# A change to a kernel

A Trainium2 kernel in raw Bass. Each change is traced through the code before it is run; then its result is given, and at the end why.

## The inputs

From the reference program:

~~~python
D_MODEL = 1024
BATCH = 1
SEQ = 512
DEPTH = 1
GLA_HEADS = 4
GLA_DK = 64
GLA_DV = 128
GLA_LOWRANK = 16
GLA_GATE_NORM = 16.0
GLA_CHUNK = 64
SWA_HEADS = 8
SWA_KV_HEADS = 2
SWA_HD = 64
WINDOW = 128
ROPE_THETA = 500000.0
ROPE_DIMS = SWA_HD // 4
N_GROUPS = 4
EXPERTS_PER_GROUP = 8
TOP_K_IN_GROUP = 2
D_EXPERT = 256
EPS = 1e-6
GLA_WIDTH = GLA_HEADS * GLA_DV
SWA_WIDTH = SWA_HEADS * SWA_HD
MIX_WIDTH = GLA_WIDTH + SWA_WIDTH
IN_SIZES = (GLA_HEADS * GLA_DK,
            GLA_HEADS * GLA_DK,
            GLA_WIDTH,
            GLA_WIDTH,
            GLA_LOWRANK,
            SWA_WIDTH,
            SWA_KV_HEADS * SWA_HD,
            SWA_KV_HEADS * SWA_HD)
IN_WIDTH = sum(IN_SIZES)
kernel_name = "hymba_gla_swa_sink_hier_moe_adaln"
_drawn_inputs = setup_inputs
def setup_inputs(seed: int = 0) -> dict:
    key = jax.random.key(seed)
    ks = jax.random.split(key, 24)
    D, L = D_MODEL, DEPTH
    nrm = lambda k, shape, s: jax.random.normal(k, shape, jnp.float32) * s
    return {
        "x": nrm(ks[0], (BATCH, SEQ, D), 1.0),
        "c": nrm(ks[1], (BATCH, D), 1.0),
        "positions": (jnp.arange(SEQ, dtype=jnp.int32)[None, :]
                      + jax.random.randint(ks[2], (BATCH, 1), 0, 1024, dtype=jnp.int32)),
        "ada_w": nrm(ks[3], (L, D, 6 * D), D ** -0.5),
        "ada_b": nrm(ks[4], (L, 6 * D), 0.02),
        "norm_mix_g": 1.0 + nrm(ks[5], (L, D), 0.02),
        "w_in": nrm(ks[6], (L, D, IN_WIDTH), D ** -0.5),
        "gla_w_a2": nrm(ks[7], (L, GLA_LOWRANK, GLA_HEADS * GLA_DK), GLA_LOWRANK ** -0.5),
        "gla_b_a2": nrm(ks[8], (L, GLA_HEADS * GLA_DK), 0.02),
        "gla_norm_g": 1.0 + nrm(ks[9], (L, GLA_HEADS, GLA_DV), 0.02),
        "swa_sinks": nrm(ks[10], (L, SWA_HEADS), 0.5),
        "w_out": nrm(ks[11], (L, MIX_WIDTH, D), MIX_WIDTH ** -0.5),
        "norm_ffn_g": 1.0 + nrm(ks[12], (L, D), 0.02),
        "w_grp": nrm(ks[13], (L, D, N_GROUPS), D ** -0.5),
        "b_grp": nrm(ks[14], (L, N_GROUPS), 0.01),
        "w_exp": nrm(ks[15], (L, D, N_GROUPS * EXPERTS_PER_GROUP), D ** -0.5),
        "b_exp": nrm(ks[16], (L, N_GROUPS * EXPERTS_PER_GROUP), 0.01),
        "w_gate": nrm(ks[17], (L, N_GROUPS, EXPERTS_PER_GROUP, D, D_EXPERT), D ** -0.5),
        "w_up": nrm(ks[18], (L, N_GROUPS, EXPERTS_PER_GROUP, D, D_EXPERT), D ** -0.5),
        "w_down": nrm(ks[19], (L, N_GROUPS, EXPERTS_PER_GROUP, D_EXPERT, D), D_EXPERT ** -0.5),
        "final_norm_g": 1.0 + nrm(ks[20], (D,), 0.02),
    }
def setup_inputs(seed=0):
    import zlib
    import numpy as np
    out = dict(_drawn_inputs(seed))
    spreads = {}
    factors = {'gla_b_a2': 5.789,
     'gla_norm_g': 7.24,
     'swa_sinks': 17.935,
     'b_grp': 20.055,
     'b_exp': 20.404,
     'final_norm_g': 9.08,
     'norm_ffn_g': 4.301}
    for name, (base, spread) in spreads.items():
        noise = np.random.default_rng([zlib.crc32(name.encode()), seed]).standard_normal(out[name].shape)
        drawn = base * np.exp(spread * noise) if base else spread * noise
        out[name] = __import__('jax').numpy.asarray(drawn.astype(out[name].dtype))
    for name, factor in factors.items():
        out[name] = (out[name] * factor).astype(out[name].dtype)
    return out
~~~

## The kernel

This version passes the check below. Parts that the changes do not touch are left out, as marked.

~~~python
from contextlib import ExitStack
import numpy as np
import concourse.bass as bass
from concourse import mybir
P = 128
SEQ, D = 512, 1024
NB = SEQ // P
KD = D // P
GH, DK, DV, RANK = 4, 64, 128, 16
CHUNK = 64
SH, SKV, HD = 8, 2, 64
ROPE = HD // 4
# ... lines 13 to 15 left out
NE = NG * EPG
F = 256
FC = F // P
# ... lines 19 to 26 left out
NCH = len(CHUNKS)
PARTS = [1, 0, 2, 4, 3, 5]
# ... lines 29 to 41 stand in the diff
AX = mybir.AxisListType.X
def _projected(n, first, second, mods=()):
    last = n + 1 == NB
    return ([first, ("gla_decay", n), ("probs_turn", n), second, *mods, ("gla_operands", n)] +
            ([] if last else [("attn_turn", n + 1)]) + [("attn_value", n), ("gla_scores", n)] +
# ... lines 47 to 62 left out
     ("norm2", 3), ("router", 2), ("places", 1), ("h_turn", 3), ("router", 3), ("places", 2), ("places", 3)]
)
# ... lines 65 to 71 stand in the diff
                 final_norm_g, out):
    h_rows = nc.dram_tensor("h_rows", [2 * SEQ, D], F32, kind="Internal").ap()
    y_rows = nc.dram_tensor("y_rows", [2 * SEQ, D], F32, kind="Internal").ap()
    table = nc.dram_tensor("pair_table", [ROWS * NE, 1], I32, kind="Internal").ap()
    with ExitStack() as ctx:
        def sb(name, shape, dt=F32):
            return ctx.enter_context(nc.sbuf_tensor(name, shape, dt))
        def sem(name):
            return ctx.enter_context(nc.semaphore(name))
# ... lines 81 to 124 left out
        gt_f = sb("gt_f", [P, D])
        gla_g = sb("gla_g", [P, GH * DV])
        sqT = sb("sqT", [P, 4, P])
        skT = sb("skT", [P, SKV, NB, P])
# ... lines 129 to 134 stand in the diff
        r16 = sb("r16", [P, P])
        ind16 = sb("ind16", [P, 2])
        blockm = sb("blockm", [P, P])
        band = sb("band", [P, 2 * P])
        ones = sb("ones", [P, P])
# ... lines 140 to 152 left out
        ps = [ctx.enter_context(nc.psum_tensor(f"ps{i}", [P, 512], F32)) for i in range(8)]
# ... lines 154 to 171 left out
        turn_ready, turn_free, ang_ready, trig_ready = (
            sem(n) for n in ('turn_ready', 'turn_free', 'ang_ready', 'trig_ready'))
# ... lines 174 to 200 left out
            sem(n) for n in ('h_turned', 'h_col'))
        logits_ready, logits_read, pairs_marked, places_ready = (
# ... lines 203 to 232 stand in the diff
            sem(n) for n in ('y_in3', 'y1_added', 'y2_added', 'y_squared'))
        y_mean, y_rstd, ynorm, out_done = (
# ... lines 235 to 240 left out
        gate_v = w_gate.rearrange("l g e (p k) f -> (l g e) p (k f)", k=KD)
        up_v = w_up.rearrange("l g e (p k) f -> (l g e) p (k f)", k=KD)
        down_v = w_down.rearrange("l g e (k p) d -> (l g e) p k d", p=P)
        SLOT = 2 * KD * F + FC * D
        slot = [ring[:, i * SLOT:(i + 1) * SLOT] for i in range(3)] + [wide[:, 0:SLOT]]
        wg_sb = [t[:, 0:KD * F].rearrange("p (k f) -> p k f", k=KD) for t in slot]
        wu_sb = [t[:, KD * F:2 * KD * F].rearrange("p (k f) -> p k f", k=KD) for t in slot]
        wd_sb = [t[:, 2 * KD * F:SLOT].rearrange("p (k d) -> p k d", k=FC) for t in slot]
# ... lines 249 to 255 stand in the diff
        rt = hreg[:, 3 * D:4 * D]
        mixT = [ring[:, at_c[0] + i * D:at_c[0] + (i + 1) * D].rearrange("p (k t) -> p k t", k=KD) for i in range(2)]
        sq2t = ring[:, at_c[0] + 2 * D:at_c[0] + 3 * D]
# ... lines 259 to 264 left out
        eidx = sb("eidx", [P, NE])
        gkey = sb("gkey", [P, NG])
# ... lines 267 to 285 stand in the diff
        y_sb = [[ring[:, (2 * b + r) * D:(2 * b + r + 1) * D] for r in range(2)] for b in range(NB)]
        x_in = [x_in0, x_in1, x_in2, x_in3]
# ... lines 288 to 293 left out
        def bank_of(stage):
            return stage[2] if stage[0:2] == ("proj", 0) else TURN[stage] % 2
# ... lines 296 to 300 left out
        def _(sp):
# ... lines 302 to 341 left out
            def expert(e, u):
                gates(e, u)
                sp.dma_start(wd_sb[u], down_v[e]).then_inc(wd_sem[u], 16)
# ... lines 345 to 356 left out
            sp.wait_ge(out_proj_done, 2 * NB)
            sp.wait_ge(squares2, 2 * NB)
# ... lines 359 to 367 stand in the diff
                    e = SLOTS * j + u
                    sp.wait_ge(e_gate_up, SLOTS * (j - 1) + u + 1)
                    gates(e, u)
                    sp.wait_ge(e_down, SLOTS * (j - 1) + u + 1)
# ... lines 372 to 392 stand in the diff
            for b in range(NB):
                for r in range(2):
                    sp.dma_start(y_sb[b][r], y_rows[r * SEQ + b * P:r * SEQ + (b + 1) * P, :])\
                        .then_inc(y_in[r][b], 16)
            for b in range(NB):
                for i in range(2):
                    cols = slice(512 * i, 512 * (i + 1))
                    sp.wait_ge(ynorm, 2 * b + i + 1)
                    sp.dma_start(out_v[b][:, cols], xres[:, b, cols]).then_inc(out_done, 16)
            sp.wait_ge(out_done, 16 * 2 * NB)
        @block.gpsimd
        def _(pool):
            n_const = [0]
            def made(ins, wait=True):
                n_const[0] += 1
                ins.then_inc(consts, 1)
                if wait:
                    pool.wait_ge(consts, n_const[0])
# ... lines 411 to 434 left out
            made(pool.affine_select(out=band[:, 0:P], in_=band[:, 0:P], compare_op=ALU.is_ge, fill=-BIG, base=-1,
                                    pattern=[[1, P]], channel_multiplier=-1))
            made(pool.affine_select(out=band[:, P:2 * P], in_=band[:, P:2 * P], compare_op=ALU.is_ge, fill=-BIG,
                                    base=0, pattern=[[-1, P]], channel_multiplier=1))
            imp = dict(allow_small_or_imprecise_dtypes=True)
# ... lines 440 to 446 stand in the diff
                pool.wait_ge(ready, n)
                pool.tensor_tensor(rstd[:, o:o + i], ssq[:, o:o + i], halfm[:, 0:i], ALU.pow).then_inc(done, 1)
# ... lines 449 to 452 left out
            pool.dma_start(table.rearrange("(p a n) o -> p a (n o)", p=P, a=2),
                           padt.unsqueeze(1).broadcast_to([P, 2, ROWS * NE // P // 2])).then_inc(table_out, 16)
            for st in MIXER_ORDER:
# ... lines 456 to 459 left out
                elif st[0] == "places":
                    b = st[1]
                    pool.wait_ge(slot_ready, b + 1)
                    if b == 0:
                        pool.wait_ge(table_out, 16)
                    for i in (b, NB + b):
                        pool.indirect_dma_start(
                            out=table, out_offset=bass.IndirectOffsetOnAxis(ap=slot_i[:, i:i + 1], axis=0),
# ... lines 468 to 540 stand in the diff
        def _(act):
            act.wait_ge(c_in, 16)
# ... lines 543 to 575 left out
            for st in MIXER_ORDER:
                kind = st[0]
                if kind in ("proj", "mod"):
                    r = TURN[st]
                    act.wait_ge(turn_ready, r + 1)
                    if kind == "proj":
# ... lines 582 to 584 left out
                        act.activation(proj[:, st[2], lo:hi], ps[bank_of(st)][:, 0:hi - lo], ACT.Copy)\
                            .then_inc(turn_free, 1)
                    else:
                        i = st[1]
                        part, cols = PARTS[i // 2], slice((i % 2) * PC, (i % 2 + 1) * PC)
# ... lines 590 to 596 stand in the diff
                elif kind == "decay_logit":
                    act.wait_ge(logit_ready, 1)
                    act.activation(loga[:, 0:2, :], ps[2][:, :].rearrange("p (b n) -> p b n", b=2), ACT.Copy)\
# ... lines 600 to 674 left out
                elif kind == "h_turn":
                    b = st[1]
                    for i in range(2):
                        act.wait_ge(h_turned, 2 * b + i + 1)
                        act.activation(hcT[:, 4 * i:4 * i + 4, :], ps[i][:, :].rearrange("p (k t) -> p k t", k=4),
                                       ACT.Copy).then_inc(h_col, 1)
# ... lines 681 to 686 left out
            act.wait_ge(router_step, 1)
# ... lines 688 to 722 stand in the diff
                for i in range(2):
                    cols = slice(512 * i, 512 * (i + 1))
                    act.wait_ge(y2_added, 2 * b + i + 1)
                    act.activation(y_sb[b][0][:, cols], xres[:, b, cols], ACT.Square, scale=D ** -0.5,
                                   accum_out=ssq[:, 8 + 4 * i + b:9 + 4 * i + b]).then_inc(y_squared, 1)
        @block.vector
        def _(dve):
            links = [0]
            def link(ins):
                links[0] += 1
                ins.then_inc(chain, 1)
                dve.wait_ge(chain, links[0])
# ... lines 735 to 816 left out
            for st in MIXER_ORDER:
# ... lines 818 to 989 left out
                elif kind == "gla_output":
# ... lines 991 to 993 left out
                    for h in range(GH):
                        dve.scalar_tensor_tensor(out=state[0:CHUNK, h, :], in0=state[CHUNK:P, h, :],
                                                 scalar=dec[CHUNK:P, 2 * h + 1:2 * h + 2], in1=kv[CHUNK:P, h, :],
                                                 op0=ALU.mult, op1=ALU.add).then_inc(gla_state, 1)
# ... lines 998 to 1002 left out
                    dve.tensor_tensor(proj[:, n, CV:CG].rearrange("p (h v) -> p h v", h=GH),
                                      ps[2][:, :].rearrange("p (h v) -> p h v", h=GH),
                                      rstd[:, 4:8].unsqueeze(2).broadcast_to([P, GH, DV]), ALU.mult)\
                                          .then_inc(gla_normed, 1)
            dve.tensor_tensor(eg, lg[:, :, 0:NG], gmax.unsqueeze(2).broadcast_to([P, NB, NG]), ALU.subtract)\
# ... lines 1008 to 1072 stand in the diff
                for i in range(2):
                    cols = slice(512 * i, 512 * (i + 1))
                    dve.scalar_tensor_tensor(out=y1[:, cols], in0=y1[:, cols], scalar=topw[:, 0, b:b + 1],
                                             in1=xres[:, b, cols], op0=ALU.mult, op1=ALU.add).then_inc(y1_added, 1)
                for i in range(2):
                    cols = slice(512 * i, 512 * (i + 1))
# ... lines 1079 to 1081 left out
                    dve.scalar_tensor_tensor(out=xres[:, b, cols], in0=y2[:, cols], scalar=topw[:, 1, b:b + 1],
                                             in1=y1[:, cols], op0=ALU.mult, op1=ALU.add).then_inc(y2_added, 1)
            def finish(b):
                dve.wait_ge(y_squared, 2 * b + 2)
                dve.scalar_tensor_tensor(out=ssq[:, 8 + b:9 + b], in0=ssq[:, 8 + b:9 + b], scalar=EPS,
                                         in1=ssq[:, 12 + b:13 + b], op0=ALU.add, op1=ALU.add).then_inc(y_mean, 1)
# ... lines 1088 to 1100 left out
        def _(pe):
# ... lines 1102 to 1141 left out
            for st in MIXER_ORDER:
# ... lines 1143 to 1313 left out
                elif kind == "places":
# ... lines 1315 to 1323 left out
                    pe.matmul(here, ustrict[:, :], cnt[:, b, :], start=b == 0, stop=True).then_inc(places_ready, 1)
                    if b == NB - 1:
                        pe.wait_ge(slot_ready, b)
                        for a in range(NB):
# ... lines 1328 to 1375 stand in the diff
            group(0, first=True)
# ... lines 1377 to 1396 stand in the diff
def kernel(**inputs):
# ... lines 1398 to 1409 left out
~~~

## The check

Each version is built for the chip and then run in the instruction-level simulator with its race detector on. The run must end, and the outputs must be finite and agree with the reference within bounds. A version can fail by a data race, a semaphore race, a deadlock, NaN or inf, wrong values, a read of memory that it has not written, or a refusal by the build. The simulator fills memory that was never written with NaN and refuses most reads of bytes that still belong to an earlier tile.

## Change 1, to the kernel above

~~~diff
--- before.py
+++ after.py
@@ -29,13 +29,14 @@
 PC = 512
 NPC = 2 * len(PARTS)
 KH = KD // 2
-CAP = 96
-EXTRA = -(-SEQ // CAP) - 1
-ROWS = (EXTRA + 1) * CAP
+TILE = 64
+DEEP = SEQ // TILE - 1
+ROWS = SEQ
+XT = 2 * SEQ // TILE - 1
 PAD = 8192
 BIG = 1.0e30
 SLOTS = 4
-AHEAD = 3
+NP = NE // 2
 F32, I32, U32 = mybir.dt.float32, mybir.dt.int32, mybir.dt.uint32
 ALU = mybir.AluOpType
 ACT = mybir.ActivationFunctionType
@@ -65,7 +66,7 @@
 FIRST = [0, 2, 1, 3] + list(range(4, NPC))
 X_BANK = [4, 5, 6, 3, 4, 5, 6, 4]
 SMALL = 16 * 9
-CONSTS = 38
+CONSTS = 39
 TURN = {s: n for n, s in enumerate(s for s in MIXER_ORDER if s[0] in ("proj", "mod"))}
 def layer_kernel(nc, x, c, positions, ada_w, ada_b, norm_mix_g, w_in, gla_w_a2, gla_b_a2, gla_norm_g,
                  swa_sinks, w_out, norm_ffn_g, w_grp, b_grp, w_exp, b_exp, w_gate, w_up, w_down,
@@ -129,6 +130,7 @@
         lowT = sb("lowT", [32, SEQ])
         wa2 = sb("wa2", [RANK + 1, GH * DK])
         fin_g = amp_f
+        gt_fh = gt_f[:, 0:D // 2]
         ident = sb("ident", [P, P])
         causal = sb("causal", [P, P])
         u16 = sb("u16", [P, P])
@@ -203,30 +205,26 @@
             sem(n) for n in ('logits_ready', 'logits_read', 'pairs_marked', 'places_ready'))
         slot_ready, router_step, router_exps, table_set = (
             sem(n) for n in ('slot_ready', 'router_step', 'router_exps', 'table_set'))
-        table_out, ids_out, tab_in = (
-            sem(n) for n in ('table_out', 'ids_out', 'tab_in'))
+        table_out, ids_out, tab_in, extra_ready = (
+            sem(n) for n in ('table_out', 'ids_out', 'tab_in', 'extra_ready'))
         w_in0, w_in1, w_in2, w_in3 = (
             sem(n) for n in ('w_in0', 'w_in1', 'w_in2', 'w_in3'))
         wd_in0, wd_in1, wd_in2, wd_in3 = (
             sem(n) for n in ('wd_in0', 'wd_in1', 'wd_in2', 'wd_in3'))
-        hg_init, idx_ready, pair_ready, dma_let = (
-            sem(n) for n in ('hg_init', 'idx_ready', 'pair_ready', 'dma_let'))
-        gath0, gath1, gath2, gath3 = (
-            sem(n) for n in ('gath0', 'gath1', 'gath2', 'gath3'))
+        hg_init, ids_ready, idx_ready, pair_ready = (
+            sem(n) for n in ('hg_init', 'ids_ready', 'idx_ready', 'pair_ready'))
+        dma_let, gath0, gath1 = (
+            sem(n) for n in ('dma_let', 'gath0', 'gath1'))
         scat0, scat1, scat2, scat3 = (
             sem(n) for n in ('scat0', 'scat1', 'scat2', 'scat3'))
         e_turned, e_tokens_dve, e_tokens_act, e_gate_up = (
             sem(n) for n in ('e_turned', 'e_tokens_dve', 'e_tokens_act', 'e_gate_up'))
-        e_silu, e_act, e_down, e_out = (
-            sem(n) for n in ('e_silu', 'e_act', 'e_down', 'e_out'))
-        ov_w, ov_idx, ov_gath = (
-            sem(n) for n in ('ov_w', 'ov_idx', 'ov_gath'))
-        ov_turned, ov_copied, ov_gate_up, ov_silu = (
-            sem(n) for n in ('ov_turned', 'ov_copied', 'ov_gate_up', 'ov_silu'))
-        ov_act, ov_down, ov_out, ov_scat = (
-            sem(n) for n in ('ov_act', 'ov_down', 'ov_out', 'ov_scat'))
-        ov_free, ov_done = (
-            sem(n) for n in ('ov_free', 'ov_done'))
+        e_silu, e_act, e_act_turned, e_act_copied = (
+            sem(n) for n in ('e_silu', 'e_act', 'e_act_turned', 'e_act_copied'))
+        e_down, e_out = (
+            sem(n) for n in ('e_down', 'e_out'))
+        ov_ids, ov_idx, ov_free, ov_done = (
+            sem(n) for n in ('ov_ids', 'ov_idx', 'ov_free', 'ov_done'))
         fg_in, y_in0, y_in1, y_in2 = (
             sem(n) for n in ('fg_in', 'y_in0', 'y_in1', 'y_in2'))
         y_in3, y1_added, y2_added, y_squared = (
@@ -249,7 +247,8 @@
         w_sem = [w_in0, w_in1, w_in2, w_in3]
         wd_sem = [wd_in0, wd_in1, wd_in2, wd_in3]
         h_stored = [h_st0, h_st1, h_st2, h_st3]
-        gath = [gath0, gath1, gath2, gath3]
+        gath = [gath0, gath1]
+        y_halves = y_rows.rearrange("r (a d) -> (r a) d", a=2)
         scat = [scat0, scat1, scat2, scat3]
         hb = hreg[:, 0:2 * D].rearrange("p (a d) -> p a d", a=2)
         hcT = hreg[:, 2 * D:3 * D].rearrange("p (k t) -> p k t", k=KD)
@@ -267,19 +266,30 @@
         ekey = sb("ekey", [P, NE])
         slot_i = sb("slot_i", [P, 2 * NB], I32)
         pair_i = sb("pair_i", [P, 2 * NB], I32)
-        steps = sb("steps", [P, EXTRA])
-        extra_i = sb("extra_i", [P, 1], I32)
-        ids = rt[0:CAP, 704:704 + NE].bitcast(I32)
-        now = rt[0:CAP, 800:808].bitcast(I32).rearrange("p (u a) -> p u a", u=4)
+        halves = sb("halves", [P, 1])
+        nths = rt[:, 924:924 + XT]
+        depths = rt[:, 940:940 + DEEP]
+        extra_i = rt[:, 948:949].bitcast(I32)
+        xtile_i = rt[:, 950:950 + 2 * XT].bitcast(I32).rearrange("p (a n) -> p a n", a=2)
+        ids = rt[:, 640:640 + NE].bitcast(I32)
+        scat_ids = rt[:, 672:672 + NE].bitcast(I32)
+        gath_ids = rt[:, 704:704 + NP].bitcast(I32)
+        now = rt[:, 720:726].bitcast(I32)
+        xids = rt[:, 726:728].bitcast(I32)
+        xrun = rt[:, 736:736 + 4 * NE].rearrange("p (a n) -> p a n", a=4)
+        xcol = rt[:, 864:864 + 4 * XT].rearrange("p (a n) -> p a n", a=4)
         EOFF = [0]
         def take(n):
             EOFF[0] += n
             return pflat[:, EOFF[0] - n:EOFF[0]]
-        hg = [take(D)[0:CAP, :] for i in range(4)]
-        heT = [take(KD * CAP).rearrange("p (k t) -> p k t", k=KD) for i in range(2)]
-        eo = [take(D)[0:CAP, :] for i in range(2)]
-        sg = [take(FC * CAP) for i in range(2)]
-        eact = [take(FC * CAP).rearrange("p (c t) -> p c t", c=FC) for i in range(2)]
+        hg = [take(D) for i in range(2)]
+        heT = [take(KD * P).rearrange("p (k t) -> p k t", k=KD) for i in range(2)]
+        eo = [take(D // 2) for i in range(SLOTS)]
+        sg = [take(F)[TILE:P, :] for i in range(2)]
+        eact = [take(F)[0:TILE, :] for i in range(2)]
+        eactT = [take(FC * TILE).rearrange("p (c t) -> p c t", c=FC) for i in range(2)]
+        xmask = take(XT * NE).rearrange("p (t n) -> p t n", t=XT)
+        xdeep = take(DEEP * NE).rearrange("p (n m) -> p n m", n=NE)
         assert EOFF[0] <= NB * WIN
         padt = shared(1, 2048, ROWS * NE // P // 2).bitcast(I32)
         mo_t = shared(0, 3 * D, D)
@@ -359,9 +369,10 @@
             sp.wait_ge(x1_done, 2 * NB)
             expert(2, 2)
             sp.wait_ge(ids_out, 16 * 2 * NB)
-            sp.dma_start(ids, table[0:CAP * NE, :].rearrange("(q e) o -> q (e o)", e=NE))\
-                .then_inc(tab_in, 16)
-            sp.wait_ge(gath[2], 16)
+            for a in range(2):
+                sp.dma_start(ids[a * TILE:(a + 1) * TILE, :],
+                             table[0:TILE * NE, :].rearrange("(q e) o -> q (e o)", e=NE)).then_inc(tab_in, 16)
+            sp.wait_ge(gath[1], 16)
             expert(3, 3)
             def refill(j):
                 for u in range(SLOTS):
@@ -372,21 +383,25 @@
                     sp.dma_start(wd_sb[u], down_v[e]).then_inc(wd_sem[u], 16)
             with sp.Fori(1, NE // SLOTS) as j:
                 refill(j)
-            sp.wait_ge(router_step, 3)
-            extra = sp.value_load(extra_i[0:1, 0:1], min_val=0, max_val=EXTRA)
+            sp.wait_ge(extra_ready, 1)
+            extra = sp.value_load(extra_i[0:1, 0:1], min_val=0, max_val=XT)
             with sp.If(extra > 0):
-                sp.wait_ge(e_down, NE)
+                sp.wait_ge(e_down, NE - SLOTS + 1)
+                sp.sem_inc(ov_free, 1)
                 with sp.Fori(0, extra) as m:
-                    with sp.Fori(0, NE) as e:
-                        sp.wait_ge(ov_free, m * NE + e + 1)
-                        sp.dma_start(slot[0][:, 0:KD * F], gate_v[e]).then_inc(ov_w, 16)
-                        sp.dma_start(slot[0][:, KD * F:2 * KD * F], up_v[e]).then_inc(ov_w, 16)
-                        sp.dma_start(wd_sb[0], down_v[e]).then_inc(ov_w, 16)
-                        with nc.allow_non_contiguous_dma("one id a place"):
-                            sp.dma_start(now[:, 0, 1:2], table[bass.ds((m + 1) * CAP * NE, CAP * NE), :]
+                    e = sp.value_load(xtile_i[0:1, 0, bass.ds(m, 1)], min_val=0, max_val=NE - 1)
+                    at = sp.value_load(xtile_i[0:1, 1, bass.ds(m, 1)], min_val=0, max_val=DEEP * TILE * NE)
+                    sp.wait_ge(ov_free, m + 1)
+                    sp.dma_start(slot[0][:, 0:KD * F], gate_v[e]).then_inc(w_sem[0], 16)
+                    sp.dma_start(slot[0][:, KD * F:2 * KD * F], up_v[e]).then_inc(w_sem[0], 16)
+                    sp.dma_start(wd_sb[0], down_v[e]).then_inc(wd_sem[0], 16)
+                    with nc.allow_non_contiguous_dma("one id a place"):
+                        for a in range(2):
+                            sp.dma_start(xids[a * TILE:(a + 1) * TILE, 0:1],
+                                         table[bass.ds(at, TILE * NE), :]
                                          .rearrange("(q e) o -> q (e o)", e=NE)[:, bass.ds(e, 1)])\
-                                             .then_inc(ov_idx, 16)
-                sp.wait_ge(ov_free, extra * NE + 1)
+                                .then_inc(ov_ids, 16)
+                sp.wait_ge(ov_free, extra + 1)
                 sp.sem_inc(ov_done, 1)
             for i in range(4):
                 sp.wait_ge(scat[i], 16 * (NE // 4))
@@ -440,7 +455,8 @@
             made(pool.iota(eidx[:, :], pattern=[[1, NE]], base=0, channel_multiplier=0, **imp))
             made(pool.iota(ekey[:, :], pattern=[[-1, NE]], base=NE, channel_multiplier=0, **imp))
             made(pool.iota(gkey[:, :], pattern=[[-1, NG]], base=NG, channel_multiplier=0, **imp))
-            made(pool.iota(steps[:, :], pattern=[[CAP, EXTRA]], base=CAP, channel_multiplier=0, **imp))
+            made(pool.memset(halves[:, :], 1.0))
+            made(pool.memset(halves[0:TILE, :], 0.0))
             made(pool.iota(pair_i[:, :], pattern=[[P, 2 * NB]], base=0, channel_multiplier=1))
             assert n_const[0] == CONSTS, n_const[0]
             def power(o, i, ready, n, done):
@@ -468,73 +484,78 @@
                             in_=pair_i[:, i:i + 1], in_offset=None).then_inc(ids_out, 16)
                 elif st == ("out_proj", 3, 0):
                     pool.wait_ge(mix_copied, 2 * NB)
-                    for i in range(4):
+                    for i in range(2):
                         pool.memset(hg[i], 0.0).then_inc(hg_init, 1)
+                    pool.iota(depths, pattern=[[TILE, DEEP]], base=TILE, channel_multiplier=0, **imp)\
+                        .then_inc(hg_init, 1)
+                    pool.iota(nths, pattern=[[1, XT]], base=0, channel_multiplier=0, **imp).then_inc(hg_init, 1)
             for b in range(NB):
                 pool.wait_ge(h_stored[b], 2 * 16)
             pool.wait_ge(hg_init, 4)
-            pool.wait_ge(tab_in, 16)
-            last_pair = pool.to_reg(2 * SEQ - 1)
+            pool.wait_ge(tab_in, 2 * 16)
+            pairs = ids.rearrange("p (n a) -> p a n", a=2)
+            for a in range(2):
+                pool.tensor_copy(gath_ids[a * TILE:(a + 1) * TILE, :], pairs[a * TILE:(a + 1) * TILE, a, :])\
+                    .then_inc(ids_ready, 1)
+            pool.tensor_scalar(scat_ids, ids, 2.0, halves[:, 0:1], ALU.mult, ALU.add).then_inc(ids_ready, 1)
+            pool.wait_ge(ids_ready, 3)
+            last_row = pool.to_reg(2 * SEQ - 1)
+            last_half = pool.to_reg(4 * SEQ - 1)
             def hold():
                 pool.sem_inc(dma_let, 1)
-            def pick(e, u):
-                pool.tensor_copy(now[:, u, 0:1], ids[:, bass.ds(e, 1)]).then_inc(idx_ready, 1)
-            def gather(from_ids, u):
-                pool.indirect_dma_start(out=hg[u], out_offset=None, in_=h_rows,
+            def gather(rows, from_ids, into, done):
+                pool.indirect_dma_start(out=into, out_offset=None, in_=h_rows,
                                         in_offset=bass.IndirectOffsetOnAxis(ap=from_ids, axis=0),
-                                        bounds_check=last_pair, oob_is_err=False).then_inc(gath[u], 16)
-            def scatter(e, u, src, done):
-                pool.indirect_dma_start(out=y_rows, out_offset=bass.IndirectOffsetOnAxis(ap=now[:, u, 1:2], axis=0),
-                                        in_=src, in_offset=None, bounds_check=last_pair, oob_is_err=False)\
+                                        bounds_check=last_row, oob_is_err=False).then_inc(done, 16)
+            def scatter(at, src, done):
+                pool.indirect_dma_start(out=y_halves, out_offset=bass.IndirectOffsetOnAxis(ap=at, axis=0),
+                                        in_=src, in_offset=None, bounds_check=last_half, oob_is_err=False)\
                     .then_inc(done, 16)
-            for e in range(AHEAD):
-                gather(ids[:, e:e + 1], e)
-            def step(e, u, j, first=False, last=False):
+            for i in range(2):
+                gather(P, gath_ids[:, i:i + 1], hg[i], gath[i])
+            def pair_ahead(n, i):
+                there = n if isinstance(n, int) else pool.snap(n + 0)
+                pool.wait_ge(e_turned, n - 1)
+                pool.tensor_copy(now[:, 4 + i:5 + i], gath_ids[:, bass.ds(there, 1)]).then_inc(idx_ready, 1)
+                pool.wait_ge(idx_ready, n - 1)
+                hold()
+                gather(P, now[:, 4 + i:5 + i], hg[i], gath[i])
+            def give(e, u, j, first):
                 here = e if isinstance(e, int) else pool.snap(e + 0)
-                if not (last and u >= 1):
-                    ahead = e + AHEAD if isinstance(e, int) else pool.snap(e + AHEAD)
-                    into = (u + AHEAD) % 4
-                    if not (first and u == 0):
-                        pool.wait_ge(e_turned, e)
-                        hold()
-                    pick(ahead, into)
-                    pool.wait_ge(idx_ready, e + 1)
-                    hold()
-                    gather(now[:, into, 0:1], into)
                 if not first:
                     pool.wait_ge(scat[u], 16 * j)
                     hold()
-                pool.tensor_copy(now[:, u, 1:2], ids[:, bass.ds(here, 1)]).then_inc(pair_ready, 1)
+                pool.tensor_copy(now[:, u:u + 1], scat_ids[:, bass.ds(here, 1)]).then_inc(pair_ready, 1)
                 pool.wait_ge(pair_ready, e + 1)
-                pool.wait_ge(e_out, 2 * (e + 1))
+                pool.wait_ge(e_out, e + 1)
                 hold()
-                scatter(e, u, eo[u % 2], scat[u])
-            for u in range(SLOTS):
-                step(u, u, 0, first=True)
+                scatter(now[:, u:u + 1], eo[u], scat[u])
+            def group(j, first=False, last=False):
+                for u in range(SLOTS):
+                    if u % 2 == 0 and not last:
+                        pair_ahead(2 * j + 2 + u // 2, u // 2)
+                    give(SLOTS * j + u, u, j, first)
+            group(0, first=True)
             with pool.Fori(1, NE // SLOTS - 1) as j:
-                for u in range(SLOTS):
-                    step(SLOTS * j + u, u, j)
-            for u in range(SLOTS):
-                step(NE - SLOTS + u, u, NE // SLOTS - 1, last=True)
-            pool.wait_ge(router_step, 3)
-            extra = pool.value_load(extra_i[0:1, 0:1], min_val=0, max_val=EXTRA)
+                group(j)
+            group(NE // SLOTS - 1, last=True)
+            pool.wait_ge(extra_ready, 1)
+            extra = pool.value_load(extra_i[0:1, 0:1], min_val=0, max_val=XT)
             with pool.If(extra > 0):
                 for i in range(4):
                     pool.wait_ge(scat[i], 16 * (NE // 4))
-                pool.sem_inc(ov_free, 1)
                 with pool.Fori(0, extra) as m:
-                    with pool.Fori(0, NE) as e:
-                        n = m * NE + e
-                        pool.wait_ge(ov_idx, (n + 1) * 16)
-                        hold()
-                        pool.indirect_dma_start(out=hg[0], out_offset=None, in_=h_rows,
-                                                in_offset=bass.IndirectOffsetOnAxis(ap=now[:, 0, 1:2], axis=0),
-                                                bounds_check=last_pair, oob_is_err=False).then_inc(ov_gath, 16)
-                        pool.wait_ge(ov_out, (n + 1) * 2)
-                        hold()
-                        scatter(e, 0, eo[0], ov_scat)
-                        pool.wait_ge(ov_scat, (n + 1) * 16)
-                        pool.sem_inc(ov_free, 1)
+                    pool.wait_ge(ov_ids, (m + 1) * 32)
+                    pool.tensor_scalar(xids[:, 1:2], xids[:, 0:1], 2.0, halves[:, 0:1], ALU.mult, ALU.add)\
+                        .then_inc(ov_idx, 1)
+                    pool.wait_ge(ov_idx, m + 1)
+                    hold()
+                    gather(TILE, xids[0:TILE, 0:1], hg[0][0:TILE, :], gath[0])
+                    pool.wait_ge(e_out, m + NE + 1)
+                    hold()
+                    scatter(xids[:, 1:2], eo[0], scat[0])
+                    pool.wait_ge(scat[0], (m + NE // SLOTS + 1) * 16)
+                    pool.sem_inc(ov_free, 1)
             for b in range(NB):
                 power(8 + b, 1, y_mean, b + 1, y_rstd)
         @block.scalar
@@ -590,7 +611,11 @@
                         dst = {2: gt_a, 4: gt_f, 3: sh_f, 5: gt_f}[part]
                         if part == 5:
                             act.wait_ge(amp_ready, 1)
-                        act.activation(dst[:, cols], ps[bank_of(st)][:, :], ACT.Copy).then_inc(turn_free, 1)
+                        if part == 5:
+                            rows = slice((i % 2) * TILE, (i % 2 + 1) * TILE)
+                            act.activation(gt_fh[rows, :], ps[bank_of(st)][rows, :], ACT.Copy).then_inc(turn_free, 1)
+                        else:
+                            act.activation(dst[:, cols], ps[bank_of(st)][:, :], ACT.Copy).then_inc(turn_free, 1)
                 elif kind == "low_turn":
                     act.wait_ge(low_turned, 1)
                     act.activation(lowT[0:RANK, :], ps[7][0:RANK, :], ACT.Copy).then_inc(low_ready, 1)
@@ -688,35 +713,41 @@
             act.activation(rt[:, 0:16], rt[:, 0:16], ACT.Exp).then_inc(router_exps, 1)
             act.wait_ge(router_step, 2)
             act.activation(rt[:, 32:36], rt[:, 32:36], ACT.Exp).then_inc(router_exps, 1)
-            def turn(e, u):
-                act.wait_ge(e_turned, e + 1)
-                act.activation(heT[u % 2][:, 4:8, :], ps[1][:, 0:4 * CAP].rearrange("p (k t) -> p k t", k=4),
-                               ACT.Copy).then_inc(e_tokens_act, 1)
+            def turn(n, i):
+                act.wait_ge(e_turned, n + 1)
+                act.activation(heT[i][:, 4:8, :], ps[1][:, :].rearrange("p (k t) -> p k t", k=4), ACT.Copy)\
+                    .then_inc(e_tokens_act, 1)
             def silu(e, u):
                 act.wait_ge(e_gate_up, e + 1)
-                act.activation(sg[u % 2], ps[2 + u % 2][:, 0:FC * CAP], ACT.Silu).then_inc(e_silu, 1)
-            def group(j, first=False, last=False):
+                act.activation(sg[u % 2], ps[2 + u % 2][0:TILE, 0:F], ACT.Silu).then_inc(e_silu, 1)
+            def hidden(e, u):
+                act.wait_ge(e_act_turned, e + 1)
+                act.activation(eactT[u % 2], ps[6 + u % 2][:, 0:FC * TILE].rearrange("p (c t) -> p c t", c=FC),
+                               ACT.Copy).then_inc(e_act_copied, 1)
+            def group(j, last=False):
                 for u in range(SLOTS):
                     e = SLOTS * j + u
                     silu(e, u)
-                    if not (last and u == SLOTS - 1):
-                        turn(e + 1, u + 1)
+                    if u % 2 and not (last and u == SLOTS - 1):
+                        turn(2 * j + (u + 1) // 2, (u + 1) // 2 % 2)
+                    hidden(e, u)
             turn(0, 0)
-            group(0, first=True)
+            group(0)
             with act.Fori(1, NE // SLOTS - 1) as j:
                 group(j)
             group(NE // SLOTS - 1, last=True)
-            act.wait_ge(router_step, 3)
-            extra = act.value_load(extra_i[0:1, 0:1], min_val=0, max_val=EXTRA)
+            act.wait_ge(extra_ready, 1)
+            extra = act.value_load(extra_i[0:1, 0:1], min_val=0, max_val=XT)
             with act.If(extra > 0):
                 with act.Fori(0, extra) as m:
-                    with act.Fori(0, NE) as e:
-                        n = m * NE + e
-                        act.wait_ge(ov_turned, n + 1)
-                        act.activation(heT[0][:, 4:8, :], ps[1][:, 0:4 * CAP].rearrange("p (k t) -> p k t", k=4),
-                                       ACT.Copy).then_inc(ov_copied, 1)
-                        act.wait_ge(ov_gate_up, n + 1)
-                        act.activation(sg[0], ps[2][:, 0:FC * CAP], ACT.Silu).then_inc(ov_silu, 1)
+                    act.wait_ge(e_turned, m + NP + 1)
+                    act.activation(heT[0][:, 4:8, 0:TILE], ps[1][:, :].rearrange("p (k t) -> p k t", k=4)[:, :, 0:TILE],
+                                   ACT.Copy).then_inc(e_tokens_act, 1)
+                    act.wait_ge(e_gate_up, m + NE + 1)
+                    act.activation(sg[0], ps[2][0:TILE, 0:F], ACT.Silu).then_inc(e_silu, 1)
+                    act.wait_ge(e_act_turned, m + NE + 1)
+                    act.activation(eactT[0], ps[6][:, 0:FC * TILE].rearrange("p (c t) -> p c t", c=FC), ACT.Copy)\
+                        .then_inc(e_act_copied, 1)
             act.wait_ge(h_ready, 2 * NB)
             act.dma_start(fin_g[:, :], final_norm_g.unsqueeze(0).broadcast_to([P, D])).then_inc(fg_in, 16)
             for b in range(NB):
@@ -1008,65 +1039,70 @@
                 .then_inc(router_step, 1)
             dve.tensor_tensor(e12, t2, t1, ALU.subtract).then_inc(router_step, 1)
             dve.wait_ge(places_ready, NB + 1)
-            link(dve.tensor_reduce(col(48)[:, 0:1], ps[2][:, 0:NE], AX, ALU.max))
-            link(dve.tensor_scalar(rt[:, 52:52 + EXTRA], steps[:, :], col(48)[:, 0:1], None, ALU.is_lt))
-            link(dve.tensor_reduce(col(60)[:, 0:1], rt[:, 52:52 + EXTRA], AX, ALU.add))
-            dve.tensor_copy(extra_i[:, :], col(60)[:, 0:1]).then_inc(router_step, 1)
+            runs, more = xrun[:, 0, :], xrun[:, 1, :]
+            dve.wait_ge(hg_init, 4)
+            link(dve.tensor_tensor(xdeep, ps[2][:, 0:NE].unsqueeze(2).broadcast_to([P, NE, DEEP]),
+                                   depths.unsqueeze(1).broadcast_to([P, NE, DEEP]), ALU.is_gt))
+            dve.tensor_reduce(more, xdeep, AX, ALU.add).then_inc(router_step, 1)
+            dve.wait_ge(router_step, 3)
+            link(dve.tensor_tensor_scan(runs, ones[:, 0:NE], more, 0.0, ALU.mult, ALU.add))
+            link(dve.tensor_copy(extra_i, runs[:, NE - 1:NE]))
+            link(dve.tensor_tensor(xmask, runs.unsqueeze(1).broadcast_to([P, XT, NE]),
+                                   nths.unsqueeze(2).broadcast_to([P, XT, NE]), ALU.is_le))
+            link(dve.tensor_reduce(xcol[:, 0, :], xmask, AX, ALU.add))
+            link(dve.tensor_tensor(xmask, xmask, more.unsqueeze(1).broadcast_to([P, XT, NE]), ALU.mult))
+            link(dve.tensor_reduce(xcol[:, 1, :], xmask, AX, ALU.add))
+            link(dve.tensor_tensor(xcol[:, 2, :], nths, xcol[:, 1, :], ALU.subtract))
+            link(dve.tensor_scalar(xcol[:, 3, :], xcol[:, 2, :], float(TILE * NE), float(TILE * NE),
+                                   ALU.mult, ALU.add))
+            link(dve.tensor_copy(xtile_i[:, 0, :], xcol[:, 0, :]))
+            dve.tensor_copy(xtile_i[:, 1, :], xcol[:, 3, :]).then_inc(extra_ready, 1)
             dve.wait_ge(router_exps, 2)
             link(dve.tensor_reduce(gate, eg, AX, ALU.add))
             link(dve.tensor_scalar(col(36), e12, 1.0, None, ALU.add))
             link(dve.tensor_tensor(col(36), col(36), gate, ALU.mult))
             link(dve.reciprocal(topw[:, 0, :], col(36)))
             dve.tensor_tensor(topw[:, 1, :], topw[:, 0, :], e12, ALU.mult)
-            def turn(e, u):
-                dve.wait_ge(e_turned, e + 1)
-                dve.tensor_copy(heT[u % 2][:, 0:4, :], ps[0][:, 0:4 * CAP].rearrange("p (k t) -> p k t", k=4))\
+            def turn(n, i):
+                dve.wait_ge(e_turned, n + 1)
+                dve.tensor_copy(heT[i][:, 0:4, :], ps[0][:, :].rearrange("p (k t) -> p k t", k=4))\
                     .then_inc(e_tokens_dve, 1)
             def product(e, u):
                 dve.wait_ge(e_silu, e + 1)
-                dve.tensor_tensor(eact[u % 2], sg[u % 2].rearrange("p (c t) -> p c t", c=FC),
-                                  ps[2 + u % 2][:, FC * CAP:2 * FC * CAP].rearrange("p (c t) -> p c t", c=FC),
-                                  ALU.mult).then_inc(e_act, 1)
+                dve.tensor_tensor(eact[u % 2], sg[u % 2], ps[2 + u % 2][TILE:P, 0:F], ALU.mult).then_inc(e_act, 1)
             def give(e, u, j, first):
                 dve.wait_ge(e_down, e + 1)
-                if not (first and u < 2):
-                    dve.wait_ge(scat[(u + 2) % 4], 16 * (j if u < 2 else j + 1))
-                for i in range(2):
-                    cols = slice(512 * i, 512 * (i + 1))
-                    dve.tensor_tensor(eo[u % 2][:, cols], ps[4 + 2 * (u % 2) + i][0:CAP, :], gt_f[0:CAP, cols],
-                                      ALU.mult).then_inc(e_out, 1)
+                if not first:
+                    dve.wait_ge(scat[u], 16 * j)
+                dve.tensor_tensor(eo[u], ps[4 + u % 2][:, :], gt_fh, ALU.mult).then_inc(e_out, 1)
             def group(j, first=False, last=False):
                 for u in range(SLOTS):
                     e = SLOTS * j + u
                     product(e, u)
-                    if not (last and u == SLOTS - 1):
-                        turn(e + 1, u + 1)
-                    if not (first and u == 0):
-                        give(e - 1, (u + 3) % 4, j - 1 if u == 0 else j, first)
+                    if u % 2 and not (last and u == SLOTS - 1):
+                        turn(2 * j + (u + 1) // 2, (u + 1) // 2 % 2)
+                    if u:
+                        give(e - 1, u - 1, j, first)
+                    elif not first:
+                        give(e - 1, SLOTS - 1, j - 1, isinstance(j, int) and j == 1)
             turn(0, 0)
             group(0, first=True)
-            with dve.Fori(1, NE // SLOTS - 1) as j:
+            group(1)
+            with dve.Fori(2, NE // SLOTS - 1) as j:
                 group(j)
             group(NE // SLOTS - 1, last=True)
-            give(NE - 1, 3, NE // SLOTS - 1, False)
-            dve.wait_ge(router_step, 3)
-            extra = dve.value_load(extra_i[0:1, 0:1], min_val=0, max_val=EXTRA)
+            give(NE - 1, SLOTS - 1, NE // SLOTS - 1, False)
+            extra = dve.value_load(extra_i[0:1, 0:1], min_val=0, max_val=XT)
             with dve.If(extra > 0):
                 with dve.Fori(0, extra) as m:
-                    with dve.Fori(0, NE) as e:
-                        n = m * NE + e
-                        dve.wait_ge(ov_turned, n + 1)
-                        dve.tensor_copy(heT[0][:, 0:4, :], ps[0][:, 0:4 * CAP].rearrange("p (k t) -> p k t", k=4))\
-                            .then_inc(ov_copied, 1)
-                        dve.wait_ge(ov_silu, n + 1)
-                        dve.tensor_tensor(eact[0], sg[0].rearrange("p (c t) -> p c t", c=FC),
-                                          ps[2][:, FC * CAP:2 * FC * CAP].rearrange("p (c t) -> p c t", c=FC),
-                                          ALU.mult).then_inc(ov_act, 1)
-                        dve.wait_ge(ov_down, n + 1)
-                        for i in range(2):
-                            cols = slice(512 * i, 512 * (i + 1))
-                            dve.tensor_tensor(eo[0][:, cols], ps[4 + i][0:CAP, :], gt_f[0:CAP, cols], ALU.mult)\
-                                .then_inc(ov_out, 1)
+                    dve.wait_ge(e_turned, m + NP + 1)
+                    dve.tensor_copy(heT[0][:, 0:4, 0:TILE],
+                                    ps[0][:, :].rearrange("p (k t) -> p k t", k=4)[:, :, 0:TILE])\
+                        .then_inc(e_tokens_dve, 1)
+                    dve.wait_ge(e_silu, m + NE + 1)
+                    dve.tensor_tensor(eact[0], sg[0], ps[2][TILE:P, 0:F], ALU.mult).then_inc(e_act, 1)
+                    dve.wait_ge(e_down, m + NE + 1)
+                    dve.tensor_tensor(eo[0], ps[4][:, :], gt_fh, ALU.mult).then_inc(e_out, 1)
             def add_experts(b):
                 y1, y2 = y_sb[b]
                 dve.wait_ge(y_in[0][b], 16)
@@ -1328,48 +1364,60 @@
                             mm = pe.matmul(ps[2][:, 0:NE], ones[:, :], cnt[:, a, :],
                                            start=a == 0, stop=a == NB - 1)
                         mm.then_inc(places_ready, 1)
-            def turn_tile(src, done):
+            def turn_tile(src, n, done):
                 for i in range(2):
                     for k in range(4 * i, 4 * i + 4):
                         rows = src.rearrange("t (p k) -> t k p", k=KD)[:, k, :]
-                        mm = pe.transpose(ps[i][:, (k % 4) * CAP:(k % 4 + 1) * CAP], rows, ident[0:CAP, 0:CAP])
+                        mm = pe.transpose(ps[i][:, (k % 4) * P:(k % 4) * P + n], rows, ident[0:n, 0:n])
                 mm.then_inc(done, 1)
-            def gate_up(bank, w, u, hx, done):
-                for m, wt in enumerate((wg_sb[w], wu_sb[w])):
-                    for f in range(FC):
-                        o = (m * FC + f) * CAP
-                        for k in range(KD):
-                            mm = pe.matmul(ps[bank][:, o:o + CAP], wt[:, k, f * P:(f + 1) * P], hx[:, k, :],
-                                           start=k == 0, stop=k == KD - 1)
+            def gate_up(bank, w, hx, done):
+                for k in range(KD):
+                    pe.matmul(ps[bank][0:TILE, 0:F], hx[:, k, :], wg_sb[w][:, k, :], start=k == 0, stop=k == KD - 1)
+                    mm = pe.matmul(ps[bank][TILE:P, 0:F], hx[:, k, :], wu_sb[w][:, k, :], start=k == 0,
+                                   stop=k == KD - 1)
+                mm.then_inc(done, 1)
+            def turn_hidden(bank, a, done):
+                for f in range(FC):
+                    mm = pe.transpose(ps[bank][:, f * TILE:(f + 1) * TILE], a[:, f * P:(f + 1) * P],
+                                      ident[0:TILE, 0:TILE])
                 mm.then_inc(done, 1)
             def down_tile(bank, w, a, done):
-                for i in range(2):
-                    for f in range(FC):
-                        mm = pe.matmul(ps[bank + i][0:CAP, :], a[:, f, :], wd_sb[w][:, f, 512 * i:512 * (i + 1)],
-                                       start=f == 0, stop=f == FC - 1)
+                for f in range(FC):
+                    for i in range(2):
+                        mm = pe.matmul(ps[bank][i * TILE:(i + 1) * TILE, :], a[:, f, :],
+                                       wd_sb[w][:, f, 512 * i:512 * (i + 1)], start=f == 0, stop=f == FC - 1)
                 mm.then_inc(done, 1)
-            def turn(e, u, j):
-                pe.wait_ge(gath[u], 16 * (j + 1))
-                turn_tile(hg[u], e_turned)
+            def turn(n, i, j):
+                pe.wait_ge(gath[i], 16 * (j + 1))
+                turn_tile(hg[i], P, e_turned)
             def down(e, u, j, first):
-                pe.wait_ge(e_act, e + 1)
+                pe.wait_ge(e_act_copied, e + 1)
                 pe.wait_ge(wd_sem[u], 16 * (j + 1))
                 if not (first and u < 2):
-                    pe.wait_ge(e_out, 2 * (e - 1))
-                down_tile(4 + 2 * (u % 2), u, eact[u % 2], e_down)
+                    pe.wait_ge(e_out, e - 1)
+                down_tile(4 + u % 2, u, eactT[u % 2], e_down)
+            def hidden(e, u):
+                pe.wait_ge(e_act, e + 1)
+                turn_hidden(6 + u % 2, eact[u % 2], e_act_turned)
             def group(j, first=False, last=False):
                 for u in range(SLOTS):
                     e = SLOTS * j + u
-                    pe.wait_ge(e_tokens_act, e + 1)
-                    pe.wait_ge(e_tokens_dve, e + 1)
+                    if u % 2 == 0:
+                        pe.wait_ge(e_tokens_act, 2 * j + u // 2 + 1)
+                        pe.wait_ge(e_tokens_dve, 2 * j + u // 2 + 1)
                     pe.wait_ge(w_sem[u], 32 * (j + 1))
                     if not (first and u < 2):
                         pe.wait_ge(e_act, e - 1)
-                    gate_up(2 + u % 2, u, u, heT[u % 2], e_gate_up)
-                    if not (last and u == SLOTS - 1):
-                        turn(e + 1, (u + 1) % 4, j + 1 if u == SLOTS - 1 else j)
-                    if not (first and u == 0):
-                        down(e - 1, (u + 3) % 4, j - 1 if u == 0 else j, first)
+                    gate_up(2 + u % 2, u, heT[u // 2][:, :, (u % 2) * TILE:(u % 2 + 1) * TILE], e_gate_up)
+                    if u == 1:
+                        turn(2 * j + 1, 1, j)
+                    elif u == 3 and not last:
+                        turn(2 * j + 2, 0, j + 1)
+                    if u:
+                        down(e - 1, u - 1, j, first)
+                    elif not first:
+                        down(e - 1, SLOTS - 1, j - 1, False)
+                    hidden(e, u)
             pe.wait_ge(slot_ready, NB)
             pe.wait_ge(router_step, 3)
             turn(0, 0, 0)
@@ -1377,20 +1425,23 @@
             with pe.Fori(1, NE // SLOTS - 1) as j:
                 group(j)
             group(NE // SLOTS - 1, last=True)
-            down(NE - 1, 3, NE // SLOTS - 1, False)
-            extra = pe.value_load(extra_i[0:1, 0:1], min_val=0, max_val=EXTRA)
+            down(NE - 1, SLOTS - 1, NE // SLOTS - 1, False)
+            pe.wait_ge(extra_ready, 1)
+            extra = pe.value_load(extra_i[0:1, 0:1], min_val=0, max_val=XT)
             with pe.If(extra > 0):
-                pe.wait_ge(e_out, 2 * NE)
+                pe.wait_ge(e_out, NE)
                 with pe.Fori(0, extra) as m:
-                    with pe.Fori(0, NE) as e:
-                        n = m * NE + e
-                        pe.wait_ge(ov_gath, (n + 1) * 16)
-                        turn_tile(hg[0], ov_turned)
-                        pe.wait_ge(ov_copied, (n + 1) * 2)
-                        pe.wait_ge(ov_w, (n + 1) * 48)
-                        gate_up(2, 0, 0, heT[0], ov_gate_up)
-                        pe.wait_ge(ov_act, n + 1)
-                        down_tile(4, 0, eact[0], ov_down)
+                    pe.wait_ge(gath[0], (m + NP // 2 + 1) * 16)
+                    turn_tile(hg[0][0:TILE, :], TILE, e_turned)
+                    pe.wait_ge(e_tokens_act, m + NP + 1)
+                    pe.wait_ge(e_tokens_dve, m + NP + 1)
+                    pe.wait_ge(w_sem[0], (m + NE // SLOTS + 1) * 32)
+                    gate_up(2, 0, heT[0][:, :, 0:TILE], e_gate_up)
+                    pe.wait_ge(e_act, m + NE + 1)
+                    turn_hidden(6, eact[0], e_act_turned)
+                    pe.wait_ge(e_act_copied, m + NE + 1)
+                    pe.wait_ge(wd_sem[0], (m + NE // SLOTS + 1) * 16)
+                    down_tile(4, 0, eactT[0], e_down)
 _INS = ["x", "c", "positions", "ada_w", "ada_b", "norm_mix_g", "w_in", "gla_w_a2", "gla_b_a2", "gla_norm_g",
         "swa_sinks", "w_out", "norm_ffn_g", "w_grp", "b_grp", "w_exp", "b_exp", "w_gate", "w_up", "w_down",
         "final_norm_g"]
~~~

### Trace

1. Hunks in order.
- Constants: TILE=64, DEEP=7, ROWS=512, XT=15, NP=16, CONSTS=39.
- `gt_fh = gt_f[:, 0:512]`.
- Semaphores: new `extra_ready`, `ids_ready`, `e_act_turned`, `e_act_copied`, `ov_ids`; `gath` has two.
- `y_halves`: 2048 rows of 512.
- Views of `rt`: `ids` 640:672, `scat_ids` 672:704, `gath_ids` 704:720, `now` 720:726, `xids` 726:728, `xrun` 736:864, `xcol` 864:924, `nths` 924:939, `depths` 940:947, `extra_i` 948, `xtile_i` 950:980. New `take` tiles.
- SP: `ids` in two halves; `expert(3, 3)` behind `gath[1]`; new overflow loop.
- Pool: `halves`, iotas, id copies, pair gathers, half-row scatters.
- ACT: part 5 into `gt_fh`; `turn`, `silu`, `hidden`.
- DVE: overflow table, `product`, `give`.
- PE: `gate_up` in partition halves of banks 2/3, `turn_hidden` in 6/7, `down_tile` in 4/5.

2. Constants and space. One `made` leaves, two arrive: 38-1+2=39, equal to CONSTS. `take` total: 2048+2048+2048+512+512+256+480+224=8128 floats, against 4096+1536+2048+384+384=8448 before, so the assert holds. The `rt` views do not overlap each other. The placement of `col` is left out. `hg_init` gets 2+1+1=4, the value Pool and DVE wait for. Semaphores: five added, eleven removed.

3. Operand partitions. `sg[i]` is `take(F)[TILE:P, :]`. `silu` reads `ps[2 + u % 2][0:TILE, 0:F]` and writes partitions 64:128, a start that differs from the input's. The Trainium skill does not say that ACT refuses this; the passing `gla_output` line writes `state[0:CHUNK]` from inputs at `CHUNK:P`, which shows the shift only for DVE. `product` reads `sg` and PSUM both at 64:128, one PSUM input, and writes 0:64. The ACT shift stays a minor build risk.

4. Accumulation. `gate_up` interleaves two groups with `start=k == 0` in one bank, on partitions 0:64 and 64:128. The Trainium skill, "PSUM — Partial Sum Buffer", states that a first matmul clears bits over the bank only on the quadrants it writes, and that groups in different quadrants are independent. Quadrants 0-1 and 2-3 are disjoint; `down_tile` has the same shape. Both are column tiles with K=128. The transposes here do not accumulate.

5. Banks 2/3. `silu` reads quadrants 0-1 after `e_gate_up >= e+1`; `product` reads 2-3 after `e_silu >= e+1`. PE rewrites the bank at e+2 after `pe.wait_ge(e_act, e - 1)`, here `e_act >= e+1`, which covers both readers. The first `gate_up` follows `pe.wait_ge(router_step, 3)`, raised after the linked read of `ps[2]` into `xdeep`.

6. Banks 0/1 and `heT`. Turn n+1 overwrites banks that ACT and DVE copied for turn n. At u=1, `turn(2j+1)` follows the u=0 waits for tokens `>= 2j+1`; at u=3, `turn(2j+2)` follows tokens `>= 2j+2`. `heT[0]` is rewritten after `e_turned >= 2j+3`, raised by a transpose behind `gate_up` of experts 4j and 4j+1; the Trainium skill, "TensorE: Matmul & The Clock Gate", states that matmuls end in program order. Totals: 16 turns, the last being turn 15 at j=7, u=1, on all three engines.

7. Banks 6/7, `eact`, `eactT`, `sg`. `hidden(e)` writes bank 6+u%2; its earlier reader is ACT's copy for e-2. `down(e-1)`, just before, waits `e_act_copied >= e`, covering it. For e=0 and e=1 the earlier mixer readers of banks 6/7 are left out. `product(e)` overwrites `eact` read by `turn_hidden(e-2)`: `e_silu >= e+1` comes after `gate_up(e)`, which stands behind it on PE. ACT overwrites `eactT` after `e_act_turned >= e+1`, behind `down(e-2)`. `sg` is rewritten after `gate_up(e)`, which waited `e_act >= e-1`. All close.

8. Banks 4/5 and `eo`. `down(e)` waits `e_out >= e-1`, one increment per expert now: e=2 needs `give(0)`. For j=1, u=0, `down(3, 3, 0, False)` waits `wd_sem[3] >= 16`, `e_out >= 2`. DVE's `give(3, 3, 0, True)` skips the `scat` wait, right for the first use of `eo[3]`; `give(7, 3, 1)` waits `scat[3] >= 16`; the last waits 112. Each `scat[u]` ends at 128.

9. Gathers. `pair_ahead(2, 0)` waits `e_turned >= 1`, so turn 0 has read `hg[0]` and the first gather has finished; `idx_ready` reaches n-1=1. n=3 waits 2 and 2. n=15 (j=6) waits 14 and 14. PE waits `gath[0] >= 16(j+2)` for turn 2j+2 and `gath[1] >= 16(j+1)` for turn 2j+1; each ends at 128. One gather per semaphore is in flight. `ids_ready >= 3` and `tab_in >= 32` are full counts. Does `gath[1] >= 16` still guard slot 3? It follows Pool's `h_stored` waits as `gath[2]` did; other users of `wide` are left out.

10. Cycles. Pool's `pair_ahead(2j+3)` needs turn 2j+1, issued at PE u=1, whose own wait is for the earlier gather. Pool's `give(4j+1)` needs `down(4j+1)` at PE u=2, which needs tokens of turn 2j+1; DVE issues that copy after `product(4j+1)`, ACT before `hidden(4j+1)`, and PE does the turn before its `hidden`. PE u=3 needs pair 2j+2, gathered at Pool u=0. No cycle forms.

11. Layout. Down half i lands on partitions 64i..64i+63; `scat_ids = 2*id + halves` gives row 2r+a of `y_halves`; `gt_fh` rows 64a hold the gate columns of half a, given `i % 2`. PAD gives 16384 > `last_half` 2047, skipped. The `tensor_scalar` takes int32 `ids` with an fp32 pointer scalar; values stay below 2^24. The part-5 write follows `amp_ready` as before.

12. Overflow. With 1024 pairs over 32 experts and large modulation, a count above 64 is likely, so this path runs. `more` = depths below the count; `runs` is its running sum; for tile m, `xcol[0]` is the expert and `xcol[3] = (m - sum + 1)*2048`, at most 7*2048. Entries past `extra` are not loaded. Counts: `w_sem[0]` 256 then +32, waited (m+9)*32; `wd_sem[0]` (m+9)*16; `gath[0]` (m+9)*16; `scat[0]` (m+9)*16; `e_turned` m+17; the rest m+33. `sp.wait_ge(e_down, 29)` frees slot 0 (expert 28). Pool overwrites `hg[0]` after all `scat` reach 128. `ov_free` is 1 from SP, then one per finished scatter.

13. Semaphore reuse. `scat[0]` passes 128 before SP's final `wait_ge(scat[i], 128)`, but SP first waits `ov_free >= extra+1`, so every scatter is complete before `y_rows` is read. DVE's `value_load(extra_i)` lost its wait; the write is closed by `link(dve.tensor_copy(extra_i, ...))`. PE reads it after `extra_ready`, which follows that link.

14. `rt` reuse. Pool writes `depths` and `nths` at `("out_proj", 3, 0)`, in the middle of the mixer. Is `rt[924:947]` touched by router or other `hreg` users then? Those lines are left out. The same holds for the readers of `pflat` beneath the shifted `take` offsets; `xmask` and `xdeep` are first written after `places_ready >= 5`.

15. Weighing. No printed line yields a race, a cycle or a miscount. The open points are the ACT partition shift and the early iota into `rt`, neither decided by printed lines. The riskiest new access is the interleaved pair of groups in one bank, closed by the disjoint slices `[0:TILE]` and `[TILE:P]` with `pe.wait_ge(e_act, e - 1)`. The version is forecast to pass.

Verdict before the run: it passes the check (chance of passing: 62 in 100).

### Result

The version failed with a data race.

~~~text
RaceCondition: Serialization hazard (Pool instruction with Q7 core 0 reading SBUF partitions 64-79 then Pool instruction with Q7 core 4 reading SBUF partitions 64-79): the earlier instruction is Pool instruction #69 and engine Pool is only synchronized with Pool instructions through #61 when the current instruction issues; two Q7 cores both reading, or both writing, the same 16 SBUF partitions at the same time can corrupt data and hang the Pool engine (seen on trn2 hardware). Make the Pool engine wait for the earlier instruction's completion before it issues the current one.
Earlier instruction:
I-470 :  PL TensorCopy out=[dt.int32@hreg_set+265920:[[4096, 64], [1, 16]]] in=[dt.int32@hreg_set+265857:[[4096, 64], [2, 16]]]  update:S[ids_ready]++1
Current instruction:
I-471 :  PL TensorScalarPtr out=[dt.int32@hreg_set+3744:[[4096, 128], [1, 32]]] in=[dt.int32@hreg_set+3712:[[4096, 128], [1, 32]], 2, dt.float32@halves_set:[[1, 128], [1, 1]]] op0=AluOpType.mult reverse0=False op1=AluOpType.add reverse1=False apply_transpose=False is_tensor_scalar_addr=False is_scalar_tensor_tensor=False is_tensor_tensor_scan=False negate_second_output=False  update:S[ids_ready]++1
~~~

## Trying a fix

The message sets Pool instruction #69, the `TensorCopy` I-470, against the current I-471, the `tensor_scalar` into `scat_ids`; Pool is synchronized only through #61. The change added both. For `a` = 1 the copy's operands start at partition 64, so its Q7 cores are counted from there and core 0 reads 64-79. The `tensor_scalar` starts at partition 0 over 128 partitions, so core 4 reads 64-79 of `ids`. Only `pool.wait_ge(ids_ready, 3)`, after both, waits for the copy. The `a` = 0 copy gives its partitions the same cores as the `tensor_scalar`. A repair must wait for both copies between them, by `ids_ready` at 2 or an explicit drain; reordering would keep the mismatch. The two `halves` memsets wait inside `made`, and the later printed Pool compute operands start at partition 0.

~~~diff
--- before.py
+++ after.py
@@ -498,4 +498,5 @@
                 pool.tensor_copy(gath_ids[a * TILE:(a + 1) * TILE, :], pairs[a * TILE:(a + 1) * TILE, a, :])\
                     .then_inc(ids_ready, 1)
+            pool.wait_ge(ids_ready, 2)
             pool.tensor_scalar(scat_ids, ids, 2.0, halves[:, 0:1], ALU.mult, ALU.add).then_inc(ids_ready, 1)
             pool.wait_ge(ids_ready, 3)
~~~

The two copies each add one to `ids_ready`, so the new wait for 2 passes only when both are complete, and it cannot deadlock. The third increment is ordered after that wait, and the wait for 3 still covers everything before the first gathers. No space or total changes. The remaining risk is a second fault that this one hid: the early iotas into `rt`, the partition shift on ACT, or the overflow loop. These keep the forecast moderate. Chance of passing: 70 in 100.

The patched version passed the check.

The run confirms that waiting for `ids_ready` at 2 removes the reported hazard; the patched version was not run on a chip. It cures the fault and gives up the overlap of the copies with the `tensor_scalar`. "A repair must wait for both copies" says too much: only the `a` = 1 copy has other cores on its partitions, though on the shared `ids_ready` only a count of 2 shows that this copy is complete. No other printed place needs the same mend.

## Why change 1 failed

The rule that decides comes from the message: two Q7 cores must not both read, or both write, the same 16 partitions at once. The Trainium skill, "GPSIMD Engine Reference", adds that consecutive Pool instructions are no barrier between cores. Before the change, `ids` and `now` were views of `rt[0:CAP, ...]` and `pick` copied from partition 0, so each partition kept its core. The message reports that this pattern can corrupt data and hang the Pool engine, as seen on trn2.

The trace in hindsight. Step 9 passed over the place with "`ids_ready >= 3` and `tab_in >= 32` are full counts." That shows only that the gathers see finished ids. It left unasked whether three Pool instructions issued back to back are ordered among themselves; step 11 checked the `tensor_scalar` for layout and values alone. Step 15's "No printed line yields a race" is therefore false.

Step 2 miscounts: twelve semaphores leave (`gath2`, `gath3` and ten `ov_` names), not eleven. Step 12's "the rest m+33" is wrong for `e_tokens_act` and `e_tokens_dve`, which PE waits for at m+17 (`m + NP + 1`), and for `ov_ids` and `ov_idx`, which Pool waits for at `(m + 1) * 32` and `m + 1`.

The patched version leaves the ACT partition shift of step 3 and the early iotas of step 14 as they were and passed, so the check found no fault in either.

To carry over. Where a change lets two Pool compute instructions cover common partitions from start partitions that give those partitions different Q7 cores, check that the later one waits for the earlier one's completion, even when both only read.
